# A change to a kernel

A Trainium2 kernel in raw Bass. Each change is traced through the code before it is run; then its result is given, and at the end why.

## The inputs

From the reference program:

~~~python
D_MODEL = 1024
BATCH = 1
SEQ = 1024
DEPTH = 1
CHUNK = 64
MIX_WIDTH = D_MODEL
CONV_WIDTH = MIX_WIDTH // 2
CONV_KERNEL = 31
HGRN_WIDTH = MIX_WIDTH - CONV_WIDTH
HGRN_HEAD_DIM = 128
HGRN_HEADS = HGRN_WIDTH // HGRN_HEAD_DIM
IN_WIDTH = 2 * CONV_WIDTH + 4 * HGRN_WIDTH
D_FF = -(-8 * D_MODEL // (3 * 256)) * 256
N_MOD = 6
EPS = 1e-6
kernel_name = "hymba_conformer_hgrn2_adaln_block"
_drawn_inputs = setup_inputs
def setup_inputs(seed: int = 0) -> dict:
    key = jax.random.key(seed)
    ks = jax.random.split(key, 20)
    nrm = lambda k, shape, s: jax.random.normal(k, shape, jnp.float32) * s
    gain = lambda k, shape: 1.0 + nrm(k, shape, 0.05)
    return {
        "x": nrm(ks[0], (BATCH, SEQ, D_MODEL), 1.0),
        "c": nrm(ks[1], (BATCH, D_MODEL), 1.0),
        "w_ada": nrm(ks[2], (DEPTH, D_MODEL, N_MOD * D_MODEL), D_MODEL ** -0.5),
        "b_ada": nrm(ks[3], (DEPTH, N_MOD * D_MODEL), 0.02),
        "g_pre_mix": gain(ks[4], (DEPTH, D_MODEL)),
        "g_post_mix": gain(ks[5], (DEPTH, D_MODEL)),
        "w_in": nrm(ks[6], (DEPTH, D_MODEL, IN_WIDTH), D_MODEL ** -0.5),
        "conv_w": nrm(ks[7], (DEPTH, CONV_KERNEL, CONV_WIDTH), CONV_KERNEL ** -0.5),
        "conv_b": nrm(ks[8], (DEPTH, CONV_WIDTH), 0.02),
        "conv_ln_g": gain(ks[9], (DEPTH, CONV_WIDTH)),
        "conv_ln_b": nrm(ks[10], (DEPTH, CONV_WIDTH), 0.02),
        "hgrn_lower_bounds": nrm(ks[11], (DEPTH, HGRN_WIDTH), 0.1),
        "hgrn_norm_g": gain(ks[12], (DEPTH, HGRN_HEAD_DIM)),
        "w_out": nrm(ks[13], (DEPTH, MIX_WIDTH, D_MODEL), MIX_WIDTH ** -0.5),
        "g_pre_ffn": gain(ks[14], (DEPTH, D_MODEL)),
        "g_post_ffn": gain(ks[15], (DEPTH, D_MODEL)),
        "w_ffn_in": nrm(ks[16], (DEPTH, D_MODEL, 2 * D_FF), D_MODEL ** -0.5),
        "w_ffn_out": nrm(ks[17], (DEPTH, D_FF, D_MODEL), D_FF ** -0.5),
    }
def setup_inputs(seed=0):
    import zlib
    import numpy as np
    out = dict(_drawn_inputs(seed))
    spreads = {}
    factors = {'conv_b': 6.503, 'conv_ln_g': 2.985, 'conv_ln_b': 8.0, 'hgrn_norm_g': 3.073}
    for name, (base, spread) in spreads.items():
        noise = np.random.default_rng([zlib.crc32(name.encode()), seed]).standard_normal(out[name].shape)
        drawn = base * np.exp(spread * noise) if base else spread * noise
        out[name] = __import__('jax').numpy.asarray(drawn.astype(out[name].dtype))
    for name, factor in factors.items():
        out[name] = (out[name] * factor).astype(out[name].dtype)
    return out
~~~

## The kernel

This version passes the check below. Parts that the changes do not touch are left out, as marked.

~~~python
from contextlib import ExitStack
import concourse.bass as bass
from concourse import mybir
F32 = mybir.dt.float32
F32R = mybir.dt.float32r
BF16 = mybir.dt.bfloat16
I32 = mybir.dt.int32
ALU = mybir.AluOpType
ACT = mybir.ActivationFunctionType
AX_X = mybir.AxisListType.X
ds = bass.ds
P = 128
D = 1024
S = 1024
KT = D // P
TT = S // P
HALF = 512
# ... lines 18 to 24 left out
EPS = 1e-6
HALVES = [1, 2, 4, 8, 16, 32, 64]
RAW = 2
WS = 3
N_IN = 6 * 4
N_OUT = KT
N_FFN = 3 * FFT
N_CHUNKS = N_IN + N_OUT + N_FFN
ROW_C, ROW_BADA, ROW_GPRE1, ROWS_FIRST, ROW_GPOST1, ROW_GPRE2, ROW_GPOST2 = 0, 8, 56, 64, 64, 72, 80
# ... lines 34 to 47 stand in the diff
LN_DVE = 3 * CT
class Tally:
    def __init__(self, eng, sem):
        self.eng, self.sem, self.n = eng, sem, 0
    def done(self, instruction):
        instruction.then_inc(self.sem, 1)
# ... lines 54 to 61 stand in the diff
    places = PLACES if period < 4 else PLACES_LAST
    return [n for n in range(len(SLOTS)) if places[n] == piece]
def slot_count(kinds, n):
    return sum(SLOTS[m] in kinds for m in range(n))
A_HEAD = slot_count(ACT_SLOTS, len(SLOTS))
D_HEAD = len(SLOTS) - A_HEAD
def build(nc, t_in, out):
    x_d = t_in["x"].rearrange("a (i p) d -> (a p) i d", p=P)
    out_d = out.rearrange("a (i p) d -> (a p) i d", p=P)
    w_ada_d = t_in["w_ada"].rearrange("l (kt p) n -> (l p) kt n", p=P)
# ... lines 72 to 76 left out
    with ctx:
        def sem(name):
            return ctx.enter_context(nc.semaphore(name))
        def group(specs):
            made = []
            with ExitStack() as place:
                for name, shape, dt in specs:
                    made.append(place.enter_context(nc.sbuf_tensor(name, shape, dt)))
            return made
        def keep(name, shape, dt=F32):
            return ctx.enter_context(nc.sbuf_tensor(name, shape, dt))
        ident = keep("ident", [P, P])
        ones = keep("ones", [P, P])
# ... lines 90 to 96 left out
        gs = keep("gs", [P, 2, KT])
# ... lines 98 to 102 left out
        ggb = keep("ggb", [P, D])
        full0 = ggb[:, :].rearrange("p (s n) -> p s n", s=2)
        scale_bias = keep("scale_bias", [P, KT])
        raw = keep("raw", [P, RAW, D])
        w_hi = keep("w_hi", [P, WS, D], F32R)
        w_lo = keep("w_lo", [P, WS, D], F32R)
        ha_hi = keep("ha_hi", [P, 4, S], F32R)
# ... lines 110 to 125 stand in the diff
        _, full1 = group([("before_full1", [P, 2 * (N_OUT - WS) + TT + 4, D], F32), ("full1", [P, 2, HALF], F32)])
        yt, gate, ufull, _, u_hi, u_lo = group([
            ("yt", [P, TT, D], F32), ("gate", [P, S], F32), ("ufull", [P, S], F32), ("x1_", [P, TT, D], F32),
            ("u_hi", [P, 2, S], F32R), ("u_lo", [P, 2, S], F32R)])
        pair = [ctx.enter_context(nc.psum_tensor(f"pair{i}", [P, S], F32)) for i in range(4)]
        def bank(i):
            return pair[i // 2][:, (i % 2) * HALF:(i % 2 + 1) * HALF]
# ... lines 133 to 140 left out
        x_loaded = [sem(f"x_loaded{i}") for i in range(TT)]
        x1_loaded = [sem(f"x1_loaded{i}") for i in range(4)]
        ada0_loaded = [sem(f"ada0_loaded{i}") for i in range(KT)]
        acc_ready = sem("acc_ready")
# ... lines 145 to 148 left out
        ss_ready = sem("ss_ready")
# ... lines 150 to 153 left out
        hi_ready = sem("hi_ready")
        h_ready = sem("h_ready")
        raw_loaded = [sem(f"raw_loaded{i}") for i in range(RAW)]
        w_split = sem("w_split")
# ... lines 158 to 165 left out
        dve_slots = sem("dve_slots")
# ... lines 167 to 176 left out
        ada_added = sem("ada_added")
        ring_free = sem("ring_free")
        tap_done = sem("tap_done")
        act_self = sem("act_self")
# ... lines 181 to 201 left out
        def bank_freed(t, n):
            if SLOTS[n] in ACT_SLOTS:
                return act_slots, A_HEAD * t + slot_count(ACT_SLOTS, n) + 1
            return dve_slots, D_HEAD * t + n - slot_count(ACT_SLOTS, n) + 1
        def slot_done(t, n):
            return pe_slots, len(SLOTS) * t + n + 1
        def slot_bank(n):
            return bank(6 + n % 2)
        def chunk_freed(g):
            kind, t, _ = CHUNKS[g]
# ... lines 212 to 214 left out
        def added(n):
            return n + 1 - (n // KT + 1)
        def t_of(half):
            if half == 1:
                return f[:, :]
            first = S - 2 * S // half
# ... lines 221 to 230 left out
        def group_bank(g):
            return bank(4 + g % 4)
        passed = sem("passed")
        loop_hi = sem("loop_hi")
        def apart(eng, *waits):
            for s_, n in waits:
                eng.wait_ge(s_, n)
            eng.sem_inc(passed, 1)
        block = ctx.enter_context(nc.Block())
        @block.sync
        def _(sp):
            def load(g, src, ready):
                if ready is not None:
                    apart(sp, (w_split, ready))
                sp.dma_start(raw[:, g % RAW, :] if src.shape[1] != KT else
                             raw[:, g % RAW, :].rearrange("p (kt c) -> p kt c", kt=KT), src
                             ).then_inc(raw_loaded[g % RAW], 16)
            def load_chunk(g):
                ready = g - 1 if g >= RAW else None
                if g < N_IN:
                    base = CHUNKS[g][2]
                    load(g, w_in_d[:, :, base * P:(base + 1) * P], ready)
                else:
                    n = g - N_IN
                    load(g, w_out_d[:, OUT_K[n]:OUT_K[n] + 1, :], ready)
            def load_ada(n):
                if n >= 32:
                    return
                if n >= 2:
                    if (n - 2) % KT == 0:
                        sp.wait_ge(ada_product, n - 1)
                    else:
# ... lines 263 to 289 stand in the diff
            for i in range(4):
                sp.dma_start(x1[:, 2 * i:2 * i + 2, :], x_d[:, 2 * i:2 * i + 2, :]).then_inc(x1_loaded[i], 16)
            G0 = N_IN + N_OUT
            load(G0, w_up_d[:, :, 0:P], G0 - 1)
# ... lines 294 to 305 left out
            for i in range(TT):
                if i < TT - 1:
                    sp.wait_ge(tail_done, TT + i + 1)
                else:
                    sp.wait_ge(last_done, 1)
                sp.dma_start(out_d[:, i, :], x1[:, i, :]).then_inc(out_stored, 16)
            sp.wait_ge(out_stored, 16 * TT)
        @block.gpsimd
        def _(pool):
            me = Tally(pool, pool_self)
            me.done(pool.memset(ident[:, :], 0.0))
            pool.memset(ones[:, :], 1.0).then_inc(consts_ready, 1)
# ... lines 318 to 320 left out
            def split(j, loads, free, to=None, after_ring=False):
                apart(pool, (raw_loaded[j % RAW], loads), *([(w_used, free)] if free is not None else []),
                      *([(ring_free, 1)] if after_ring else []))
                hi, lo = to if to is not None else (w_hi[:, j % WS, :], w_lo[:, j % WS, :])
# ... lines 325 to 327 left out
                pool.tensor_tensor(lo, src, hi, ALU.subtract).then_inc(w_split, 1)
            def low(g):
                pool.wait_ge(hi_done, g - WS + 1)
# ... lines 331 to 334 left out
            def add_ada(n):
                pool.wait_ge(ada_product, n + 1)
                if n % KT > 1:
                    pool.wait_ge(ada_added, added(n) - 1)
                pool.tensor_tensor(acc[:, :], acc[:, :], ada[:, n % 2, :], ALU.add).then_inc(ada_added, 1)
# ... lines 340 to 347 left out
            for n, half in enumerate(HALVES):
# ... lines 349 to 351 left out
                                           pattern=[[-2 * half, blocks], [0, half]], channel_multiplier=1))
                me.wait()
                me.done(pool.affine_select(out=m, in_=m, compare_op=ALU.is_ge, fill=0.0, base=half - 1,
                                           pattern=[[2 * half, blocks], [0, half]], channel_multiplier=-1))
            me.wait()
            pool.sem_inc(consts_ready, 1)
            split_at(2)
            pool.wait_ge(h_ready, 16)
            pool.memset(pmat[:, :, :], 0.0).then_inc(p_clear, 1)
            for g in range(N_IN):
                if g > 20:
                    mix_head(g - 21)
                if WS <= g + 2 < N_IN:
# ... lines 365 to 374 stand in the diff
                with pool.Fori(r0, r0 + turns) as r:
                    for j in range(6):
                        pool.wait_ge(raw_loaded[j % RAW], r * 16 * (6 // RAW) + 16 * (j // RAW + 1))
                        pool.wait_ge(w_used, r * 6 + (j - WS + 1))
                        pool.sem_inc(passed, 1)
                        pool.tensor_copy(w_hi[:, j % WS, :], raw[:, j % RAW, :]).then_inc(loop_hi, 1)
                        pool.wait_ge(loop_hi, r * 6 + (j + 1 - 6 * r0))
                        pool.tensor_tensor(w_lo[:, j % WS, :], raw[:, j % RAW, :], w_hi[:, j % WS, :], ALU.subtract
                                           ).then_inc(w_split, 1)
            def split_some(first, last):
# ... lines 385 to 389 left out
            pool.wait_ge(pe_slots, HEADS * len(SLOTS))
# ... lines 391 to 396 left out
            first = -(-(G0 + WS) // 6) * 6
# ... lines 398 to 400 left out
            for i in range(TT - 1):
                pool.wait_ge(tail_read, TT + i + 1)
                pool.tensor_tensor(x1[:, i, :], x1[:, i, :], tail_tmp[:, i % 2, :], ALU.add).then_inc(tail_done, 1)
        @block.scalar
        def _(act):
            me = Tally(act, act_self)
            def root_mean_square(src, junk, col, which, count):
                me.done(act.activation(junk, src, ACT.Square, accum_out=ss[:, which, col:col + 1]))
                me.wait()
                return act.activation(rs[:, which, col:col + 1], ss[:, which, col:col + 1], ACT.Sqrt,
                                      scale=1.0 / count, bias=EPS)
# ... lines 412 to 422 left out
            act.activation(cond[:, :], bank(7)[:, 0:KT], ACT.Silu).then_inc(cond_ready, 1)
            def hi_parts(call, full, groups):
                for g in groups:
                    kt, half = turn_group(g)
                    if g % 2:
                        act.wait_ge(turned, 16 * call + g + 1)
                        if g > 1:
                            act.wait_ge(h_ready, 16 * call + g - 1)
                        act.activation(full[:, 1, :], bank(4 * call + g % 4), ACT.Identity, scale=gs[:, call, kt:kt + 1],
                                       bias=mod[:, 24 * call + kt:24 * call + kt + 1]).then_inc(full_act, 1)
# ... lines 433 to 451 stand in the diff
            def high(g):
                act.wait_ge(raw_loaded[g % RAW], 16 * (g // RAW + 1))
                act.wait_ge(w_used, g - WS + 1)
                act.activation(w_hi[:, g % WS, :], raw[:, g % RAW, :], ACT.Copy).then_inc(hi_done, 1)
            def evacuate(g):
                kind, t, _ = CHUNKS[g]
                src = pair[g % 2][:, :]
# ... lines 459 to 461 left out
                if kind == "gate":
                    if t:
                        act.wait_ge(u_evac, t)
                    act.activation(sg[:, :], src, ACT.Sigmoid).then_inc(chunk_evac, 1)
                elif kind == "i":
                    if t:
                        act.wait_ge(*slot_done(t - 1, 1))
                    act.activation(vt[:, :], src, ACT.Copy).then_inc(chunk_evac, 1)
                elif kind == "f":
                    if t:
                        act.wait_ge(*slot_done(t - 1, 13))
                        act.wait_ge(level, 8 * t)
                    me.done(act.activation(f[:, :], src, ACT.Sigmoid))
                    act.activation(qk[:, 1, :], src, ACT.Sigmoid, scale=-1.0).then_inc(chunk_evac, 1)
# ... lines 476 to 481 left out
                elif kind == "q":
                    if t:
                        act.wait_ge(*slot_done(t - 1, 17))
# ... lines 485 to 487 left out
                        act.wait_ge(mix_ready, t)
                    act.activation(og[:, :], src, ACT.Silu).then_inc(chunk_evac, 1)
            def product(n):
# ... lines 491 to 497 stand in the diff
                half = [m for m in range(len(SLOTS)) if SLOTS[m] == SLOTS[n]].index(n)
                turns = slice(4 * half, 4 * half + 4)
                src = slot_bank(n)
                if SLOTS[n] in ("VT", "KDT"):
                    act.wait_ge(*slot_done(t, n))
                    dst = v if SLOTS[n] == "VT" else kdt
                    act.activation(dst[:, turns, :], src.rearrange("s (c n) -> s c n", n=P), ACT.Copy
                                   ).then_inc(act_slots, 1)
                elif SLOTS[n] == "O":
                    act.wait_ge(*slot_done(t, n))
                    if half == 0 and t:
                        act.wait_ge(*slot_done(t - 1, 19))
# ... lines 510 to 513 left out
                    if half:
                        act.preload_act_table_set("natural_log_exp_and_others")
                        act.wait_ge(ss_head, TT * (t + 1))
                        act.activation(rs[:, 2, :], ss[:, 2, :], ACT.Ln, scale=1.0 / P, bias=EPS).then_inc(rs_head, 1)
                        act.wait_ge(rs_head, 2 * t + 1)
                        act.activation(rs[:, 2, :], rs[:, 2, :], ACT.Exp, scale=-0.5).then_inc(rs_head, 1)
                        act.wait_ge(rs_head, 2 * t + 2)
                elif SLOTS[n] == "OT":
                    act.wait_ge(*slot_done(t, n))
                    act.activation(ot[:, t, half * HALF:(half + 1) * HALF], src, ACT.Copy,
                                   scale=vec[:, ROW_NG:ROW_NG + 1]).then_inc(act_slots, 1)
            def evacuate_y(t):
                act.wait_ge(tap_done, 2 * TAPS * (t + 1))
                act.activation(y4[:, t, :], pair[2][:, :], ACT.Identity, bias=vec[:, ROW_CB + t:ROW_CB + t + 1]
                               ).then_inc(y_evac, 1)
            def ln_step(piece):
# ... lines 530 to 535 stand in the diff
                if piece == 28:
                    act.wait_ge(ln_pe, 2)
                    act.activation(pair[2][:, :], pair[2][:, :], ACT.Ln, scale=1.0 / (CT * P), bias=EPS).then_inc(ln_act, 1)
                    act.wait_ge(ln_act, CT + 1)
                    act.activation(pair[2][:, :], pair[2][:, :], ACT.Exp, scale=-0.5).then_inc(ln_act, 1)
# ... lines 541 to 543 left out
            high(WS)
            for period in range(5):
                for piece in range(0 if period else 16, 40 if period < 4 else 32):
                    c, k = divmod(piece, KT)
                    g = 5 * period + c
                    if k == 0:
                        evacuate(g - 1)
                        if WS <= g + 2 < N_IN:
                            high(g + 2)
                    if period and piece == (U_AT if period < 4 else 12):
                        evacuate_y(period - 1)
                    for n in slots_at(period, piece):
# ... lines 556 to 564 stand in the diff
                               bias=vec[:, ROW_LNB + t:ROW_LNB + t + 1]).then_inc(ln_act, 1)
            def mix_high(n, src):
                kt = OUT_K[n]
                act.activation((ha_hi if kt < 4 else hb_hi)[:, kt % 4, :], src, ACT.Copy).then_inc(mix_hi, 1)
            evacuate(N_IN - 1)
# ... lines 570 to 577 left out
            def tail_norm(src, junk, i):
                root_mean_square(src, junk, i, 1, D).then_inc(tail_ss, 1)
            def x1_norm(i):
                act.wait_ge(tail_done, i + 1)
                root_mean_square(x1[:, i, :], tail_tmp[:, 1, :], i, 3, D).then_inc(x1_ss, 1)
            for i in range(TT):
                act.wait_ge(w_used, N_IN + i + 1)
# ... lines 585 to 590 left out
            def silu_gate(e, used, first=False):
# ... lines 592 to 594 left out
                act.activation(gate[:, :], pair[0][:, :], ACT.Silu).then_inc(gate_silu, 1)
            def u_hi_part(e, slot):
                act.wait_ge(ufull_ready, e + 1)
                act.activation(u_hi[:, slot, :], ufull[:, :], ACT.Copy).then_inc(uhi_ready, 1)
# ... lines 599 to 613 left out
        def _(dve):
            me = Tally(dve, dve_self)
            dve.sem_inc(y_added, CREDIT)
            dve.wait_ge(vec_turned, 1)
            dve.tensor_copy(vec[:, 0:ROWS_FIRST], bank(7)[:, 0:ROWS_FIRST]).then_inc(vec_ready, 1)
            dve.wait_ge(vec_ready, 1)
            me.done(dve.tensor_scalar(scale_bias[:, :], vec[:, ROW_BADA + KT:ROW_BADA + 2 * KT], 1.0, None, ALU.add))
            def other_vectors():
# ... lines 622 to 626 left out
                dve.tensor_tensor(lb_tmp[:, 0, :], lbv, lbv, ALU.subtract).then_inc(vec_ready, 1)
            def lower_bounds():
# ... lines 629 to 633 left out
                me.done(dve.tensor_tensor(lb_tmp[:, 2, :], lb_tmp[:, 3, :], lb_tmp[:, 3, :], ALU.subtract))
                me.wait()
                dve.tensor_scalar(one_less_lb[:, :], lb_tmp[:, 2, :], -1.0, 1.0, ALU.mult, ALU.add).then_inc(vec_ready, 1)
            def normalise(dst, src, col, which):
# ... lines 638 to 649 stand in the diff
                        me.wait(behind=1)
                        i_ = dve.scalar_tensor_tensor(out=dst, in0=src, scalar=cond[:, j:j + 1], in1=dst,
                                                      op0=ALU.mult, op1=ALU.add)
# ... lines 653 to 659 stand in the diff
                dve.scalar_tensor_tensor(out=gs[:, 0, kt:kt + 1], in0=sums[:, 1:2], scalar=scale_bias[:, kt:kt + 1],
                                         in1=vec[:, ROW_GPRE1 + kt:ROW_GPRE1 + kt + 1], op0=ALU.add, op1=ALU.mult)
# ... lines 662 to 697 stand in the diff
                    kt, half = turn_group(g)
                    dve.wait_ge(hi_ready, 16 * call + g + 1)
                    cols = slice(half * HALF, (half + 1) * HALF)
                    hi = (ha_hi if kt < 4 else hb_hi)[:, kt % 4, cols]
                    dve.tensor_tensor((ha_lo if kt < 4 else hb_lo)[:, kt % 4, cols], full[:, g % 2, :], hi,
                                      ALU.subtract).then_inc(h_ready, 1)
# ... lines 704 to 720 left out
            def gated(t):
# ... lines 722 to 725 left out
                dve.tensor_tensor(u[:, TAPS - 1:], sg[:, :], pair[(5 * t + 1) % 2][:, :], ALU.mult).then_inc(u_evac, 1)
# ... lines 727 to 758 left out
            def extend(half):
                blocks = S // (2 * half)
                part = list(qk[:, :, :].ap[0])
# ... lines 762 to 771 left out
            def dve_slot(t, n):
# ... lines 773 to 781 left out
                elif SLOTS[n] == "DIAG":
# ... lines 783 to 787 left out
                    dve.copy_predicated(pmat[:, 4 * half:4 * half + 4, :], mask, src.rearrange("s (i n) -> s i n", n=P)
                                        ).then_inc(dve_slots, 1)
                elif SLOTS[n] == "S":
# ... lines 791 to 795 left out
                    dve.wait_ge(*bank_freed(t, n - 1))
                    place(n, 1 << half).then_inc(dve_slots, 1)
                elif SLOTS[n] == "O":
                    if half:
                        dve.wait_ge(rs_head, 2 * (t + 1))
                        for h in range(2):
                            by = rs[:, 2, 4 * h:4 * h + 4].unsqueeze(2).to_broadcast([P, 4, P])
                            dve.tensor_tensor(on[:, 4 * h:4 * h + 4, :], slot_bank(n - 1 + h).rearrange("s (i n) -> s i n", n=P),
                                              by, ALU.mult).then_inc(dve_slots, 1)
                else:
                    me.wait()
                    for c in range(4 * half, 4 * half + (3 if half else 4)):
# ... lines 808 to 810 left out
                        else:
                            me.wait()
                            me.done(dve.scalar_tensor_tensor(out=state[:, c + 1, :], in0=state[:, c, :],
                                                             scalar=t_of(P)[:, c:c + 1], in1=cs,
                                                             op0=ALU.mult, op1=ALU.add))
                    me.wait()
                    dve.sem_inc(dve_slots, 1)
            def ln_sum(t):
# ... lines 819 to 825 stand in the diff
                                         op0=ALU.mult, op1=ALU.add).then_inc(ln_dve, 1)
            def add_square(t):
# ... lines 828 to 839 stand in the diff
                if 17 <= piece < 21:
                    if piece == 17:
                        dve.wait_ge(ln_pe, 1)
                    centre(piece - 17)
                if 22 <= piece < 25:
                    add_square(piece - 21)
            def split_head(n):
# ... lines 847 to 851 left out
                dve.tensor_tensor(hb_lo[:, kt % 4, :], ot[:, n, :], hb_hi[:, kt % 4, :], ALU.subtract).then_inc(mix_lo, 1)
            for period in range(5):
                for piece in range(0 if period else 16, 40 if period < 4 else 32):
                    if period < 4 and piece == U_AT:
                        gated(period)
                    taps(period, piece)
                    for n in slots_at(period, piece):
                        dve_slot(period - 1, n)
                    if period == 4:
# ... lines 861 to 868 stand in the diff
                        dve.tensor_tensor(gg[:, 0, :], mod[:, 16:24], vec[:, ROW_GPOST1:ROW_GPOST1 + KT], ALU.mult
                                          ).then_inc(mod_ready, 1)
                        dve.tensor_tensor(gg[:, 1, :], mod[:, 40:48], vec[:, ROW_GPOST2:ROW_GPOST2 + KT], ALU.mult
                                          ).then_inc(mod_ready, 1)
            def mix_low(n, src):
                kt = OUT_K[n]
                hi, lo = (ha_hi, ha_lo) if kt < 4 else (hb_hi, hb_lo)
                dve.wait_ge(mix_hi, n - 2)
                dve.tensor_tensor(lo[:, kt % 4, :], src, hi[:, kt % 4, :], ALU.subtract).then_inc(mix_lo, 1)
            dve.wait_ge(ln_act, CT + 2)
            for t in range(CT):
                dve.tensor_tensor(y4[:, t, :], y4[:, t, :], pair[2][:, :], ALU.mult).then_inc(ln_dve, 1)
            dve.wait_ge(act_slots, HEADS * A_HEAD)
            dve.wait_ge(*chunk_freed(N_IN - 1))
# ... lines 883 to 885 left out
            dve.tensor_copy(ggb[:, :], pair[3][:, :]).then_inc(ggb_ready, 1)
# ... lines 887 to 895 left out
            def residual(i):
# ... lines 897 to 899 left out
                dve.tensor_tensor(x1[:, i, :], x1[:, i, :], tail_tmp[:, 1, :], ALU.add).then_inc(tail_done, 1)
# ... lines 901 to 962 left out
            dve.scalar_tensor_tensor(out=x1[:, i, :], in0=tail_tmp[:, i % 2, :], scalar=rs[:, 1, i:i + 1],
                                     in1=x1[:, i, :], op0=ALU.mult, op1=ALU.add).then_inc(last_done, 1)
        @block.tensor
        def _(pe):
            pe.wait_ge(consts_ready, 2)
            pe.wait_ge(c_loaded, 16)
            pe.transpose(bank(7)[:, 0:KT], rows_a[0:KT, :], ident[0:KT, 0:KT]).then_inc(c_turned, 1)
# ... lines 970 to 977 left out
            def turn_tiles(call, src, groups):
                for g in groups:
# ... lines 980 to 982 left out
                    for i in range(4):
                        tile = 4 * half + i
                        pe.wait_ge(xs_ready, TT * call + tile + 1)
                        i_ = pe.transpose(bank(4 * call + g % 4)[:, i * P:(i + 1) * P],
# ... lines 987 to 1002 stand in the diff
                    pe.wait_ge(full0_ready, g - 3)
                for i in range(4):
                    pe.wait_ge(xs_ready, 4 * half + i + 1)
                    i_ = pe.matmul(group_bank(g)[:, i * P:(i + 1) * P], x0[:, 4 * half + i, kt * P:(kt + 1) * P],
# ... lines 1007 to 1013 stand in the diff
                pe.wait_ge(h_ready, g + 1)
                for n in range(2):
                    if g == 0:
                        pe.wait_ge(w_split, n + 1)
                    for s_, (a, b) in enumerate([(w_hi, hi), (w_hi, lo), (w_lo, hi)]):
                        i_ = pe.matmul(pair[n][:, cols], a[:, n, w], b[:, kt % 4, cols], start=kt == 0 and s_ == 0,
# ... lines 1020 to 1036 stand in the diff
                if g + 3 < 16:
                    turn_x(g + 3)
            def split_product(dst, slot, w_cols, x_hi, x_lo, first, last):
                wh, wl = w_hi[:, slot, w_cols], w_lo[:, slot, w_cols]
                steps = [(wh, x_hi), (wh, x_lo), (wl, x_hi)]
                for s_, (w, x) in enumerate(steps):
                    for half in range(2):
                        cols = slice(half * HALF, (half + 1) * HALF)
                        i_ = pe.matmul(dst[:, cols], w, x[:, cols], start=first and s_ == 0, stop=last and s_ == 2)
                return i_
            def project(dst, slot):
                for kt in range(KT):
                    hi, lo = (ha_hi, ha_lo) if kt < 4 else (hb_hi, hb_lo)
# ... lines 1050 to 1052 left out
            def pe_slot(t, n):
# ... lines 1054 to 1056 left out
                if len(SLOTS) * t + n >= 2:
                    pe.wait_ge(*(bank_freed(t, n - 2) if n >= 2 else bank_freed(t - 1, n + len(SLOTS) - 2)))
                kind = SLOTS[n]
                cols = lambda i: slice(i * P, (i + 1) * P)
# ... lines 1061 to 1064 left out
                elif kind == "M":
                    pe.wait_ge(ada_added, added(KT * t + KT - 1))
# ... lines 1067 to 1081 left out
                elif kind == "C":
                    pe.wait_ge(*bank_freed(t, 13))
                    for i in turns[:3] if half else turns:
                        i_ = pe.matmul(dst[:, cols(i % 4)], kdt[:, i, :], v[:, i, :], start=True, stop=True)
                elif kind == "O":
                    pe.wait_ge(*bank_freed(t, 15 if half else 14))
# ... lines 1088 to 1093 left out
                else:
                    pe.wait_ge(*bank_freed(t, 17 if half else 16))
                    for i in turns:
                        i_ = pe.transpose(dst[:, cols(i % 4)], on[:, i, :], ident[:, :])
                i_.then_inc(pe_slots, 1)
            def channel_sums(dst, src):
                for half in range(2):
                    cols = slice(half * HALF, (half + 1) * HALF)
                    i_ = pe.matmul(dst[:, cols], ones[:, :], src[:, cols], start=True, stop=True)
                i_.then_inc(ln_pe, 1)
# ... lines 1104 to 1114 stand in the diff
                    g = 5 * period + c
                    if kt == 0:
                        pe.wait_ge(w_split, g + 1)
                        if g >= 2:
                            pe.wait_ge(*chunk_freed(g - 2))
                    n = kt
                    if g == N_IN - 1:
                        kt = (kt + 4) % KT
                    hi, lo = (ha_hi, ha_lo) if kt < 4 else (hb_hi, hb_lo)
# ... lines 1124 to 1138 left out
            def token_product(dst, x_hi, x_lo, wh, wl, first, last):
                for s_, (x, w) in enumerate([(x_hi, wh), (x_hi, wl), (x_lo, wh)]):
                    for half in range(2):
                        cols = slice(half * HALF, (half + 1) * HALF)
                        i_ = pe.matmul(dst[:, cols], x, w[:, cols], start=first and s_ == 0, stop=last and s_ == 2)
                return i_
            def out_tile(i, steps):
                tokens = slice(i * P, (i + 1) * P)
                for n in steps:
                    if i == (2 if n < WS else 0):
                        pe.wait_ge(w_split, N_IN + n + 1)
                        pe.wait_ge(mix_lo, n + 1)
                    kt = OUT_K[n]
                    hi, lo = (ha_hi, ha_lo) if kt < 4 else (hb_hi, hb_lo)
# ... lines 1153 to 1184 left out
            def project_half(dst, slot, half):
                cols = slice(half * HALF, (half + 1) * HALF)
                for kt in range(KT):
                    hi, lo = (ha_hi, ha_lo) if kt < 4 else (hb_hi, hb_lo)
# ... lines 1189 to 1240 left out
def kernel(**inputs):
# ... lines 1242 to 1246 left out
    for name, shape in _SHAPES:
# ... lines 1248 to 1250 left out
        t_in[name] = nc.dram_tensor(f"in_{name}", a.shape, mybir.dt.from_np(a.dtype), kind="ExternalInput").ap()
# ... lines 1252 to 1255 left out
~~~

## The check

Each version is built for the chip and then run in the instruction-level simulator with its race detector on. The run must end, and the outputs must be finite and agree with the reference within bounds. A version can fail by a data race, a semaphore race, a deadlock, NaN or inf, wrong values, a read of memory that it has not written, or a refusal by the build. The simulator fills memory that was never written with NaN and refuses most reads of bytes that still belong to an earlier tile.

## Change 1, to the kernel above

~~~diff
--- before.py
+++ after.py
@@ -34,14 +34,14 @@
 ROW_CB, ROW_LNG, ROW_LNB, ROW_LB, ROW_NG, ROWS = 88, 92, 96, 100, 104, 105
 CONV_KINDS = (("gate", 4), ("val", 0), ("i", 16), ("f", 12), ("q", 8))
 CHUNKS = [(kind, t, base + t) for t in range(4) for kind, base in CONV_KINDS] + [("og", t, 20 + t) for t in range(4)]
-SLOTS = ["VT", "VT", "M", "DIAG", "DIAG"] + ["S"] * 7 + ["KDT", "KDT", "C", "C", "O", "O", "OT", "OT"]
+SLOTS = ["VT", "VT", "DIAG", "DIAG"] + ["S"] * 7 + ["M", "KDT", "KDT", "C", "C", "O", "O", "OT", "OT"]
 ACT_SLOTS = ("VT", "KDT", "OT")
-PLACES = [0, 1, 2, 4, 5, 7, 10, 13, 16, 19, 22, 25, 27, 28, 30, 31, 33, 34, 38, 39]
-PLACES_LAST = [0, 0, 1, 3, 4, 6, 8, 9, 11, 13, 14, 16, 18, 19, 20, 21, 24, 25, 30, 31]
+PLACES = [0, 1, 4, 5, 7, 10, 13, 16, 19, 22, 25, 26, 27, 28, 30, 31, 33, 34, 38, 39]
+PLACES_LAST = [0, 0, 3, 4, 6, 8, 9, 11, 13, 14, 16, 17, 18, 19, 20, 21, 24, 25, 30, 31]
 U_AT = 16
-ADA_OPS = [(0,), (1, 2), (3, 4), (5, 6), (7,)]
-ADA_FIRST = [(), (), (0, 1), (2, 3, 4), (5, 6, 7)]
-ADA_RING = 7
+ADA_RING = 3
+GROUPS = [(0, 0), (1, 0), (0, 1), (1, 1)] + [(kt, half) for kt in range(2, KT) for half in range(2)]
+M_SLOT = 11
 TAPS_FIRST = 37
 VEC_LOADS = 9
 CREDIT = 1
@@ -54,8 +54,9 @@
         self.n += 1
     def wait(self, behind=0):
         self.eng.wait_ge(self.sem, self.n - behind)
-def ada_ops(g):
-    return ADA_OPS[g % 5] if g >= 5 else ADA_FIRST[g]
+def ada_rows(g):
+    t, c = divmod(g - 3, 5)
+    return [KT * t + 2 * c, KT * t + 2 * c + 1] if 0 <= t < 4 and c < 4 else []
 def slots_at(period, piece):
     if period == 0:
         return []
@@ -110,16 +111,14 @@
         ha_lo = keep("ha_lo", [P, 4, S], F32R)
         hb_hi = keep("hb_hi", [P, 4, S], F32R)
         hb_lo = keep("hb_lo", [P, 4, S], F32R)
-        x0, ada0, acc0, diag = group([("x0", [P, TT, D], F32), ("ada0", [P, ADA_RING, KT, 2, P], F32),
-                                      ("acc0", [P, 2, 2, 2 * P], F32), ("diag", [P, TT, P], F32)])
+        x0, ada0, acc0, diag = group([("x0", [P, TT, D], F32), ("ada0", [P, ADA_RING, KT, 2, 2 * P], F32),
+                                      ("acc0", [P, 2, 2, 4 * P], F32), ("diag", [P, TT, P], F32)])
         qk, f, tt, vt, v, pmat, kdt, state, on, ot, y4, og, ada, acc, sg, u = group([
             ("qk", [P, 2, S], F32), ("f", [P, S], F32), ("tt", [P, S], F32), ("vt", [P, S], F32),
             ("v", [P, TT, P], F32), ("pmat", [P, TT, P], F32), ("kdt", [P, TT, P], F32), ("state", [P, TT, P], F32),
             ("on", [P, TT, P], F32), ("ot", [P, HEADS, S], F32), ("y4", [P, CT, S], F32), ("og", [P, S], F32),
             ("ada", [P, 2, D], F32), ("acc", [P, D], F32), ("sg", [P, S], F32), ("u", [P, S + TAPS - 1], F32)])
-        _, ln_f, _, ln_sq = group([
-            ("before_ln", [P, 10 * S + 8 * S + S], F32), ("ln_f", [P, 2, S], F32), ("before_sq", [P, S], F32),
-            ("ln_sq", [P, 2, S], F32)])
+        ln_sum_, ln_sum_sq, ln_sq = sg, u[:, 0:S], ada
         wo_hi, wo_lo, x1, xs, tail_tmp = group([
             ("wo_hi", [P, N_OUT - WS, D], F32R), ("wo_lo", [P, N_OUT - WS, D], F32R), ("x1", [P, TT, D], F32),
             ("xs", [P, 4, D], F32), ("tail_tmp", [P, 2, D], F32)])
@@ -263,27 +262,32 @@
                         sp.wait_ge(ada_added, added(n - 2))
                 t, j = divmod(n, KT)
                 sp.dma_start(ada[:, n % 2, :], w_ada_d[:, j, (t + 2) * D:(t + 3) * D]).then_inc(ada_loaded[n % 2], 16)
+            columns = w_ada_d[:, :, 0:2 * D].rearrange("p j (s n) -> p j s n", s=2)
+            def load_block(b):
+                if b >= ADA_RING:
+                    sp.wait_ge(acc_ready, b - ADA_RING + 1)
+                for q in range(4):
+                    rows, s_ = slice(q // 2 * 4, q // 2 * 4 + 4), q % 2
+                    sp.dma_start(ada0[:, b % ADA_RING, rows, s_, :], columns[:, rows, s_, b * 2 * P:(b + 1) * 2 * P]
+                                 ).then_inc(ada0_loaded[2 * b + q // 2], 16)
+            load_block(0)
             for i in range(TT):
+                if i == 4:
+                    for g in range(RAW):
+                        load_chunk(g)
                 sp.dma_start(x0[:, i, :], x_d[:, i, :]).then_inc(x_loaded[i], 16)
-            columns = w_ada_d[:, :, 0:2 * D].rearrange("p j (s n) -> p j s n", s=2)
-            for kt in range(KT):
-                if kt >= ADA_RING:
-                    sp.wait_ge(acc_ready, kt - ADA_RING + 1)
-                for s_ in range(2):
-                    sp.dma_start(ada0[:, kt % ADA_RING, :, s_, :], columns[:, :, s_, kt * P:(kt + 1) * P]).then_inc(ada0_loaded[kt], 16)
-                if kt < RAW:
-                    load_chunk(kt)
-            for g in range(RAW, 4):
+            for b in range(1, 4):
+                load_block(b)
+            for g in range(RAW, 5):
                 load_chunk(g)
             sp.wait_ge(h_ready, 16)
             load_ada(0)
             load_ada(1)
             for g in range(N_IN):
-                if g + 4 < N_IN + WS:
+                if 0 < g < N_IN + WS - 4:
                     load_chunk(g + 4)
-                if g < 20:
-                    for j in ada_ops(g):
-                        load_ada(g // 5 * KT + j + 2)
+                for n in ada_rows(g):
+                    load_ada(n + 2)
             for g in range(N_IN + WS, N_IN + N_OUT):
                 load_chunk(g)
             sp.wait_ge(mix_lo, N_OUT)
@@ -365,10 +369,9 @@
                     low(g + 2)
                 elif g + 2 >= N_IN:
                     split_at(g + 2)
-                if g < 20:
-                    for j in ada_ops(g):
-                        if j:
-                            add_ada(g // 5 * KT + j)
+                for n in ada_rows(g):
+                    if n % KT:
+                        add_ada(n)
             split_at(N_IN + 2)
             def split_rounds(first, turns):
                 r0 = first // 6
@@ -433,19 +436,26 @@
                     act.wait_ge(*modulated(call, g))
                     dst = (ha_hi if kt < 4 else hb_hi)[:, kt % 4, half * HALF:(half + 1) * HALF]
                     act.activation(dst, full[:, g % 2, :], ACT.Copy).then_inc(hi_ready, 1)
-            for i in range(TT):
-                act.wait_ge(x_loaded[i], 16)
-                root_mean_square(x0[:, i, :], pair[1][:, :], i, 0, D).then_inc(ss_ready, 1)
-            for g in range(16):
-                kt, half = divmod(g, 2)
+            def squares(tiles):
+                for i in tiles:
+                    act.wait_ge(x_loaded[i], 16)
+                    root_mean_square(x0[:, i, :], pair[1][:, :], i, 0, D).then_inc(ss_ready, 1)
+            def full_and_high(g):
+                kt, half = GROUPS[g]
                 act.wait_ge(turned, g + 1)
                 if g >= 2:
                     act.wait_ge(h_ready, g - 1)
-                act.activation(full0[:, half, :], group_bank(g), ACT.Identity, scale=gs[:, 0, kt:kt + 1],
+                act.activation(full0[:, g % 2, :], group_bank(g), ACT.Identity, scale=gs[:, 0, kt:kt + 1],
                                bias=mod[:, kt:kt + 1]).then_inc(full0_ready, 1)
                 act.wait_ge(full0_ready, g + 1)
                 dst = (ha_hi if kt < 4 else hb_hi)[:, kt % 4, half * HALF:(half + 1) * HALF]
-                act.activation(dst, full0[:, half, :], ACT.Copy).then_inc(hi_ready, 1)
+                act.activation(dst, full0[:, g % 2, :], ACT.Copy).then_inc(hi_ready, 1)
+            squares(range(4))
+            for g in range(2):
+                full_and_high(g)
+            squares(range(4, TT))
+            for g in range(2, 16):
+                full_and_high(g)
             act.wait_ge(vec_ready, 2)
             act.activation(lb_tmp[:, 1, :], lb_tmp[:, 0, :], ACT.Exp).then_inc(cond_ready, 1)
             act.wait_ge(vec_ready, 3)
@@ -491,7 +501,7 @@
                 t, j = divmod(n, KT)
                 act.wait_ge(ada_loaded[n % 2], 16 * (n // 2 + 1))
                 if j == 0 and t:
-                    act.wait_ge(*slot_done(t - 1, 2))
+                    act.wait_ge(*slot_done(t - 1, M_SLOT))
                 dst = ada[:, n % 2, :] if j else acc[:, :]
                 act.activation(dst, ada[:, n % 2, :], ACT.Copy, scale=cond[:, j:j + 1]).then_inc(ada_product, 1)
             def act_slot(t, n):
@@ -530,6 +540,8 @@
                 if 20 <= piece < 24:
                     t = piece - 20
                     act.wait_ge(ln_dve, t + 1)
+                    if t == 0:
+                        act.wait_ge(ada_added, added(4 * KT - 1))
                     if t >= 2:
                         act.wait_ge(ln_added, CT - 1 + t - 1)
                     act.activation(ln_sq[:, t % 2, :], y4[:, t, :], ACT.Square).then_inc(ln_act, 1)
@@ -556,9 +568,8 @@
                         act_slot(period - 1, n)
                     if period == 4:
                         ln_step(piece)
-                    if period < 4 and k in (2, 4, 6):
-                        for j in ada_ops(g)[k // 2 - 1:k // 2]:
-                            product(KT * period + j)
+                    if k in (4, 6) and ada_rows(g):
+                        product(ada_rows(g)[k // 2 - 2])
             def swish(t):
                 act.wait_ge(ln_dve, CT + t + 1)
                 act.activation(y4[:, t, :], y4[:, t, :], ACT.Silu, scale=vec[:, ROW_LNG + t:ROW_LNG + t + 1],
@@ -638,12 +649,12 @@
                 me.done(dve.reciprocal(rs[:, which, col:col + 1], rs[:, which, col:col + 1]))
                 me.wait()
                 return dve.tensor_scalar(dst, src, rs[:, which, col:col + 1], None, ALU.mult)
-            def sum_rows(kt, rows):
+            def sum_rows(b, rows):
                 for j in rows:
-                    src = ada0[:, kt % ADA_RING, j, :, :].rearrange("p s n -> p (s n)")
-                    dst = acc0[:, kt % 2, j % 2, :]
-                    if j == 0:
-                        dve.wait_ge(ada0_loaded[kt], 32)
+                    src = ada0[:, b % ADA_RING, j, :, :].rearrange("p s n -> p (s n)")
+                    dst = acc0[:, b % 2, j % 2, :]
+                    if j % 4 == 0:
+                        dve.wait_ge(ada0_loaded[2 * b + j // 4], 32)
                     if j < 2:
                         i_ = dve.tensor_scalar(dst, src, cond[:, j:j + 1], None, ALU.mult)
                     else:
@@ -653,7 +664,8 @@
                     me.done(i_)
                 if rows[-1] == KT - 1:
                     me.wait()
-                    dve.sem_inc(acc_ready, 1)
+                    dve.tensor_tensor(acc0[:, b % 2, 0, :], acc0[:, b % 2, 0, :], acc0[:, b % 2, 1, :], ALU.add
+                                      ).then_inc(acc_ready, 1)
             def scale_shift(kt):
                 dve.wait_ge(mod0_summed, kt + 1)
                 sums = bank(4 + 2 * (kt % 2))
@@ -662,36 +674,55 @@
                 dve.tensor_tensor(mod[:, kt:kt + 1], sums[:, 0:1], vec[:, ROW_BADA + kt:ROW_BADA + kt + 1], ALU.add
                                   ).then_inc(mod0_ready, 1)
             def low_half(g):
-                kt, half = divmod(g, 2)
+                kt, half = GROUPS[g]
                 dve.wait_ge(hi_ready, g + 1)
                 cols = slice(half * HALF, (half + 1) * HALF)
                 hi, lo = (ha_hi, ha_lo) if kt < 4 else (hb_hi, hb_lo)
-                dve.tensor_tensor(lo[:, kt % 4, cols], full0[:, half, :], hi[:, kt % 4, cols], ALU.subtract
+                dve.tensor_tensor(lo[:, kt % 4, cols], full0[:, g % 2, :], hi[:, kt % 4, cols], ALU.subtract
                                   ).then_inc(h_ready, 1)
             def norm_diagonal(i):
+                dve.wait_ge(ss_ready, i + 1)
                 me.done(dve.reciprocal(rs[:, 0, i:i + 1], rs[:, 0, i:i + 1]))
                 me.wait()
                 dve.tensor_scalar(diag[:, i, :], ident[:, :], rs[:, 0, i:i + 1], None, ALU.mult).then_inc(xs_ready, 1)
             dve.wait_ge(consts_ready, 2)
-            for i in range(TT):
-                dve.wait_ge(ss_ready, i + 1)
-                norm_diagonal(i)
             dve.wait_ge(cond_ready, 1)
             sum_rows(0, range(KT))
+            for i in range(4):
+                norm_diagonal(i)
+            scale_shift(0)
+            scale_shift(1)
             other_vectors()
-            scale_shift(0)
-            sum_rows(1, range(KT))
-            for kt in range(KT):
-                if kt < KT - 2:
-                    sum_rows(kt + 2, range(2))
-                low_half(2 * kt)
-                if kt < KT - 2:
-                    sum_rows(kt + 2, range(2, 4))
-                if kt < KT - 1:
-                    scale_shift(kt + 1)
-                low_half(2 * kt + 1)
-                if kt < KT - 2:
-                    sum_rows(kt + 2, range(4, KT))
+            low_half(0)
+            low_half(1)
+            for i in range(4, TT):
+                norm_diagonal(i)
+            sum_rows(1, range(4))
+            low_half(2)
+            sum_rows(1, range(4, 6))
+            low_half(3)
+            sum_rows(1, range(6, KT))
+            scale_shift(2)
+            scale_shift(3)
+            sum_rows(2, range(4))
+            low_half(4)
+            sum_rows(2, range(4, 6))
+            low_half(5)
+            sum_rows(2, range(6, KT))
+            scale_shift(4)
+            low_half(6)
+            low_half(7)
+            sum_rows(3, range(4))
+            scale_shift(5)
+            low_half(8)
+            sum_rows(3, range(4, KT))
+            low_half(9)
+            scale_shift(6)
+            low_half(10)
+            low_half(11)
+            scale_shift(7)
+            for g in range(12, 16):
+                low_half(g)
             lower_bounds()
             def modulate(call, full, groups):
                 def lo(g):
@@ -819,7 +850,7 @@
                 dve.wait_ge(y_evac, t + 1)
                 if t > 1:
                     dve.wait_ge(ln_added, t - 1)
-                dve.tensor_tensor(ln_f[:, 0, :], y4[:, 0, :] if t == 1 else ln_f[:, 0, :], y4[:, t, :], ALU.add
+                dve.tensor_tensor(ln_sum_[:, :], y4[:, 0, :] if t == 1 else ln_sum_[:, :], y4[:, t, :], ALU.add
                                   ).then_inc(ln_added, 1)
             def centre(t):
                 dve.scalar_tensor_tensor(out=y4[:, t, :], in0=pair[2][:, :], scalar=-1.0 / (CT * P), in1=y4[:, t, :],
@@ -828,12 +859,10 @@
                 dve.wait_ge(ln_act, t + 1)
                 if t > 1:
                     dve.wait_ge(ln_added, CT + t - 2)
-                dve.tensor_tensor(ln_f[:, 1, :], ln_sq[:, 0, :] if t == 1 else ln_f[:, 1, :], ln_sq[:, t % 2, :], ALU.add
+                dve.tensor_tensor(ln_sum_sq[:, :], ln_sq[:, 0, :] if t == 1 else ln_sum_sq[:, :], ln_sq[:, t % 2, :], ALU.add
                                   ).then_inc(ln_added, 1)
             def ln_step(piece):
                 if piece in (4, 8):
-                    if piece == 4:
-                        dve.wait_ge(*slot_done(3, 2))
                     ln_sum(piece // 4)
                 if piece == 13:
                     ln_sum(3)
@@ -861,8 +890,8 @@
                         ln_step(piece)
                     if period == 4 and 28 <= piece < 31:
                         split_head(piece - 28)
-                    if period == 4 and piece == 2:
-                        dve.wait_ge(dve_slots, D_HEAD * 3 + 1)
+                    if period == 4 and piece == 18:
+                        dve.wait_ge(*bank_freed(3, M_SLOT))
                         dve.scalar_tensor_tensor(out=gs[:, 1, :], in0=mod[:, 32:40], scalar=1.0,
                                                  in1=vec[:, ROW_GPRE2:ROW_GPRE2 + KT], op0=ALU.add, op1=ALU.mult
                                                  ).then_inc(mod_ready, 1)
@@ -987,16 +1016,16 @@
                                           src[:, tile % src.shape[1], kt * P:(kt + 1) * P], ident[:, :])
                     i_.then_inc(turned, 1)
             def mod_sums(kt):
-                pe.wait_ge(acc_ready, kt + 1)
+                pe.wait_ge(acc_ready, kt // 2 + 1)
                 if kt >= 2:
                     pe.wait_ge(full0_ready, 2 * kt - 3)
                 for s_ in range(2):
-                    for part in range(2):
-                        i_ = pe.matmul(bank(4 + 2 * (kt % 2))[:, s_:s_ + 1], acc0[:, kt % 2, part, s_ * P:(s_ + 1) * P],
-                                       ones[:, 0:1], start=part == 0, stop=part == 1)
+                    first = s_ * 2 * P + kt % 2 * P
+                    i_ = pe.matmul(bank(4 + 2 * (kt % 2))[:, s_:s_ + 1], acc0[:, kt // 2 % 2, 0, first:first + P],
+                                   ones[:, 0:1], start=True, stop=True)
                 i_.then_inc(mod0_summed, 1)
             def turn_x(g):
-                kt, half = divmod(g, 2)
+                kt, half = GROUPS[g]
                 if half == 0:
                     pe.wait_ge(mod0_ready, kt + 1)
                 if g >= 4:
@@ -1007,7 +1036,7 @@
                                    diag[:, 4 * half + i, :], start=True, stop=True)
                 i_.then_inc(turned, 1)
             def project_group(g):
-                kt, half = divmod(g, 2)
+                kt, half = GROUPS[g]
                 cols = slice(half * HALF, (half + 1) * HALF)
                 w = slice(kt * P, (kt + 1) * P)
                 hi, lo = (ha_hi, ha_lo) if kt < 4 else (hb_hi, hb_lo)
@@ -1020,17 +1049,27 @@
                                        stop=kt == KT - 1 and s_ == 2)
                     if g == 2 * KT - 1:
                         i_.then_inc(w_used, 1)
+            mod_sums(0)
+            mod_sums(1)
+            turn_x(0)
+            turn_x(1)
             pe.wait_ge(vec_loaded, 16 * VEC_LOADS)
             pe.wait_ge(vec_ready, 1)
             pe.transpose(bank(7)[:, 0:ROWS], rows_a[:, :], ident[0:ROWS, 0:ROWS])
             pe.transpose(bank(7)[:, P:P + TAPS * CT], rows_b[:, :], ident[0:TAPS * CT, 0:TAPS * CT]).then_inc(vec_turned, 1)
-            mod_sums(0)
-            turn_x(0)
+            project_group(0)
+            project_group(1)
+            turn_x(2)
             pe.wait_ge(vec_ready, 2)
-            turn_x(1)
-            mod_sums(1)
-            turn_x(2)
-            for g in range(16):
+            turn_x(3)
+            project_group(2)
+            mod_sums(2)
+            project_group(3)
+            turn_x(4)
+            mod_sums(3)
+            turn_x(5)
+            turn_x(6)
+            for g in range(4, 16):
                 project_group(g)
                 if g % 2 == 0 and g // 2 + 2 < KT:
                     mod_sums(g // 2 + 2)
@@ -1104,11 +1143,11 @@
             def ln_step(piece):
                 if piece == 16:
                     pe.wait_ge(ln_added, CT - 1)
-                    channel_sums(pair[2], ln_f[:, 0, :])
+                    channel_sums(pair[2], ln_sum_[:, :])
                 if piece == 26:
                     pe.wait_ge(ln_added, 2 * (CT - 1))
                     pe.wait_ge(ln_dve, CT)
-                    channel_sums(pair[2], ln_f[:, 1, :])
+                    channel_sums(pair[2], ln_sum_sq[:, :])
             for period in range(5):
                 for piece in range(0 if period else 16, 40 if period < 4 else 32):
                     c, kt = divmod(piece, KT)
~~~

### Trace

1. Hunks in order.
- Constants: "M" moves from slot 2 to slot 11; `PLACES` follow; `ADA_RING` 3; `GROUPS`; `M_SLOT`.
- `ada_rows(g)` replaces `ada_ops`.
- `ada0`, `acc0` doubled in width; `ln_sum_`, `ln_sum_sq`, `ln_sq` alias `sg`, `u`, `ada`.
- SP: `load_block`, x loads, chunk and ada load order.
- Pool: `add_ada` by `ada_rows`.
- ACT: `squares`, `full_and_high` interleaved; `M_SLOT` wait; new `ada_added` wait; `product` placement.
- DVE: `sum_rows` by block, new add on `acc_ready`; prologue order; ln names; mod wait at piece 18.
- PE: `mod_sums` single matmul; prologue order on banks 4 to 7; ln names.

2. Prologue liveness. `GROUPS`: g0=(0,0), g1=(1,0), g2=(0,1), g3=(1,1), then g=(g//2, g%2). `group_bank(g)` is bank 4+g%4; `mod_sums(kt)` writes bank 4 (even kt) or 6 (odd kt).
PE `mod_sums(0)`, `(1)` need `acc_ready` 1, from `sum_rows(0)`. `turn_x(0)`, `(1)` need `mod0_ready` 1, 2 and `xs_ready` up to 4; DVE gives them before `other_vectors`. `other_vectors` (body mostly left out) follows; PE's transposes need only `vec_loaded`, `vec_ready` 1. `project_group(0)`, `(1)` need `low_half(0)`, `(1)`, and `w_split` 1, 2, whose chunks now load after x tile 3 with no wait. `turn_x(2)` needs `xs_ready` 8, given after `squares(range(4, TT))`. No cycle so far.

3. Later prologue. `mod_sums(2)` waits `acc_ready` 2, after `low_half(3)`, which needs `turn_x(3)`, already issued. `turn_x(4)` needs `scale_shift(2)`; `mod_sums(3)` follows; DVE `scale_shift(3)` waits it; `turn_x(6)` needs `mod0_ready` 4. Loop: g=4 `mod_sums(4)` needs `acc_ready` 3, given after `low_half(5)` (needs `turn_x(5)`, issued) and before `scale_shift(4)`. g=6 `mod_sums(5)`: DVE ran `low_half(6)`, `(7)` first; `turn_x(7)` was issued at g=4. g=8 `mod_sums(6)` needs `acc_ready` 4, before `low_half(9)`; `sum_rows(3)` needs `load_block(3)`, waiting `acc_ready` 1. g=10 `mod_sums(7)` after `low_half(10)`; `low_half(11)` needs `turn_x(11)` from g=8. The chain runs to the end.

4. Bank 7 and the vector transposes. Before, `pe.wait_ge(vec_ready, 2)` preceded all use of bank 7 by `turn_x(3)`; it still stands before `turn_x(3)`. The transposes wait `vec_ready` 1, the copy out of bank 7. ACT's `cond` read of bank 7 is ordered through `cond_ready`, `acc_ready`, `mod_sums(0)`. Closed.

5. Banks 4 and 6, writer against reader.
- `turn_x(0)` into bank 4 waits `mod0_ready` 1, the last reader of sums 0. Closed.
- `turn_x(1)` into bank 5 waits `mod0_ready` 2; thus `turn_x(2)` into bank 6 is after `scale_shift(1)`. Closed.
- `mod_sums(2)` into bank 4 waits `full0_ready` 1 (g0 read). Closed.
- `mod_sums(3)` into bank 6 waits `full0_ready` 3 (g2 read). Closed.
- `turn_x(6)` into bank 6 waits `mod0_ready` 4. `mod_sums(4)` bank 4 waits `full0_ready` 5 (g4). Closed.

6. `gs` write against ACT's read. `scale_shift(kt)` writes `gs[:, 0, kt]` with no increment and then `mod` with `mod0_ready`; order unchanged. ACT g2, g3 use kt 0, 1, covered by `turned`. Holds.

7. `acc0` reuse. Block b writes `acc0[:, b % 2]`. `sum_rows(2)` overwrites slot 0, read by `mod_sums(0)`, `(1)`; DVE waited `mod0_summed` 2 in `scale_shift(1)`. `sum_rows(3, range(4))` overwrites slot 1, read by `mod_sums(2)`, `(3)`; `scale_shift(3)` came earlier. The new add reads both parts after `me.wait()`. Rows 0, 1 of block 2 write `acc0[:,0,0]` written by the add of block 0; ordered through `acc_ready`, PE, `mod0_summed`. With `me.wait(behind=1)` row j waits row j-2 even across split calls, since `low_half` does not tally. Columns: `first = s_*256 + kt%2*128` matches layout (s, 256). Correct.

8. `ada0_loaded[2b + q//2]`: two DMAs each, waited at 32; indices 0 to 7 exist. Sound. Size: `ada0` 3·8·2·256·4 = 48 KiB against 56 KiB before; `acc0` 8 against 4 KiB. It shrinks. The group now places `acc0` at 80 KiB, `diag` at 88 KiB; all are dead before `h_ready` 16, which SP and Pool wait for.

9. `squares` uses `pair[1]` as junk output. Before, all eight ran before any `turn_x`, so before `project_group`. Now `squares(range(4, TT))` runs on ACT after `full_and_high(0)`, `(1)`. `project_group(g)` writes `pair[n][:, cols]` for n in 0, 1, so `pair[1]`. Question: what orders the two? `project_group(0)` waits `h_ready` 1 and `w_split` 1, 2. `h_ready` 1 comes from `low_half(0)`, after `hi_ready` 1, from `full_and_high(0)`. `project_group(1)` waits `h_ready` 2, after `hi_ready` 2, the last ACT instruction before `squares(range(4, TT))`. ACT's squares wait only `x_loaded[i]` and `me.wait()` in `root_mean_square`; none waits on PE. PE learns of squares 4 to 7 only in `turn_x(2)` through `xs_ready` 5 to 8, which is issued after `project_group(0)` and `(1)`. So `act.activation(junk, src, ACT.Square, ...)` writing all of `pair[1][:, :]` (banks 2, 3) and the matmuls into `pair[1][:, 0:512]` (bank 2) have no order either way. The Trainium skill, PSUM — Partial Sum Buffer, states that two engines on one bank and quadrant at once collide, and that engine writes leave the written bits alone, so later matmuls would add onto the junk squares. Even without overlap, a square landing after `project_group(0)` destroys the partial sum of chunk 1. The write-write pair is unordered on every schedule: a data race.

10. Chunk loads: 0, 1 early, 2 to 4 next, then g+4 for g=1 to 22 (N_IN+WS-4 = 23): 5 to 26, then 27 onward. Complete.

11. `ada_rows`: g=3..6 rows 0..7, g=8..11 rows 8..15, to g=21 rows 30, 31. M for t runs in period t+1 at piece 26 (g=5t+8, k=2) and needs `added(8t+7)` from g=5t+6. `product(8(t+1))` at g=5t+8, k=4 (piece 28) waits slot 11 done. Consistent. In period 4, g=21 is pieces 8 to 15, M at 17, DVE wait at 18. The "DIAG" and "S" bodies with their slot indices are left out.

12. LN aliases. `sg` is written by `ln_sum(1)` at period 4 piece 4, after `gated(3)` on DVE, through `u_evac`; `u` after taps; `ada` squares wait `added(31)` = 28, the final count of 4·7 adds. No "gate" chunk follows in period 4. Nothing found here.

13. Weighing. Steps 2 and 3 show no deadlock; the banks 4 to 7 close. Step 9 finds ACT's junk writes to `pair[1]` unordered with PE's accumulation there, early in the prologue and certain to be unordered. The race detector should stop the run there, before wrong values could show. Forecast: a data race on `pair[1]`.

Verdict before the run: it fails with a data race (chance of passing: 4 in 100).

### Result

The version failed with a data race.

~~~text
PsumBankConflict: PSUM bank conflict (core 0): PE WRITE(pair1) and the earlier Activation WRITE(pair1) both use PSUM bank 2, partitions 0-31, and nothing orders them: the earlier instruction is Activation instruction #26 and engine PE is only synchronized with Activation instructions through #23.
Prior Instruction I-735 : ACT Activation wait:S[x_loaded4]>=16 out=[dt.float32@pair1_set:[[1024, 128], [1, 1024]], dt.float32@ss_set+4:[[32, 128], [1, 1]]] in=[dt.float32@x0_set+4096:[[8192, 128], [1, 1024]], 0, 1, 0] func=ActivationFunctionType.Square  update:S[act_self]++1
Current Instruction I-2833 :  PE Matmult wait:S[w_split]>=2 out=[dt.float32@pair1_set:[[1024, 128], [1, 512]]] in=[dt.float32r@ha_hi_set:[[4096, 128], [1, 512]], dt.float32r@w_hi_set+1024:[[3072, 128], [1, 128]]] start_tensor_calc=True stop_tensor_calc=False tile_size=(128, 128) tile_position=(0, 0) 
~~~

## Trying a fix

Step 9 found this fault. PE's matmul I-2833 writes `pair1` in bank 2; Activation instruction #26, I-735, is the `Square` of x tile 4 (`x_loaded4`), and PE is synchronized only through #23. The late squares need a discard area outside the accumulators; free columns of `u` keep the overlap.

~~~diff
--- before.py
+++ after.py
@@ -440,5 +440,5 @@
                 for i in tiles:
                     act.wait_ge(x_loaded[i], 16)
-                    root_mean_square(x0[:, i, :], pair[1][:, :], i, 0, D).then_inc(ss_ready, 1)
+                    root_mean_square(x0[:, i, :], u[:, TAPS - 1:], i, 0, D).then_inc(ss_ready, 1)
             def full_and_high(g):
                 kt, half = GROUPS[g]
~~~

The printed sizes put `u` at 92 KiB of its group, exactly where `diag` ends, so no prologue tile shares its bytes. The slice is S wide, and `gated(0)` overwrites it after DVE has waited for `ss_ready` 8. No wait is added, hence no deadlock. What remains is a left-out early use of `u`, or a second fault among the moved slots or the LN aliases that this stop hid. These weigh less than the evidence for a pass. Chance of passing: 77 in 100.

The patched version passed the check.

The run confirms that `u[:, TAPS - 1:]` is free for the squares of all eight tiles; the patched version was not run on a chip. The patch cures the fault: the Activation engine no longer writes banks 2 and 3 there, no wait is added, and the new prologue order stays whole. The 92 KiB offset rests partly on left-out values of `HEADS` and `CT`, which the reference's widths give as 4 each. No other printed place needs mending.

## Why change 1 failed

The rule comes from the Trainium skill, PSUM — Partial Sum Buffer: two engines must not touch one bank and quadrant without an order. In the earlier kernel all eight squares preceded the first `full0` activation, so `hi_ready` and `h_ready` ordered them before `project_group`.

A chip is exposed too (not run): by that page an overlap raises a collision error, and a square landing after the matmuls replaces the partial sum.

The trace in hindsight. Step 9 decided it, and its forecast of the pair that meets was right.

Step 7 has one false detail: of rows 0 and 1 of block 2, only row 0 writes `acc0[:, 0, 0]`. By `j % 2`, row 1 writes `acc0[:, 0, 1]`, which the add of block 0 only read. The same chain through `acc_ready` and `mod0_summed` orders both rows, so the step's conclusion stands.

Steps 2, 8, 11 and 12 rested partly on left-out lines (`other_vectors`, buffer overlap, the slot bodies, the taps). The patched version keeps that code and passed, which settles those doubts for the simulator only.

To carry over. When instructions with a throwaway output are moved in an engine's stream, check who else uses that scratch memory at the new place: a junk write into a PSUM bank needs the same order against any other engine's access to that bank and quadrant as a real one.
